# A change to a kernel

A Trainium2 kernel in raw Bass. Each change is traced through the code before it is run; then its result is given, and at the end why.

## The inputs

From the reference program:

~~~python
D_MODEL = 1024
BATCH = 1
SEQ = 256
DEPTH = 2
N_MEM = 256
D_FF = 2816
EPS = 1e-6
GLA_HEADS = 4
GLA_DK = D_MODEL // 2 // GLA_HEADS
GLA_DV = D_MODEL // GLA_HEADS
GLA_GATE_RANK = 16
GLA_GATE_TAU = 16.0
GLA_CHUNK = 64
MLA_HEADS = 8
MLA_Q_RANK = 384
MLA_KV_RANK = 256
MLA_NOPE = 128
MLA_ROPE = 64
MLA_DV = 128
ROPE_BASE = 10000.0
Q_BLOCK = 128
MEM_HEADS = 4
MEM_DH = 128
MEM_Q_WIDTH = MEM_HEADS * MEM_DH
MIX_WIDTH = D_MODEL + MEM_Q_WIDTH
GLA_WIDTHS = (GLA_HEADS * GLA_DK, GLA_HEADS * GLA_DK, GLA_HEADS * GLA_DV,
              GLA_GATE_RANK, GLA_HEADS * GLA_DV, MEM_Q_WIDTH)
GLA_IN = sum(GLA_WIDTHS)
GLA_SPLITS = tuple(int(c) for c in np.cumsum(GLA_WIDTHS)[:-1])
MLA_WIDTHS = (MLA_Q_RANK, MLA_KV_RANK, MLA_ROPE, MEM_Q_WIDTH)
MLA_IN = sum(MLA_WIDTHS)
MLA_SPLITS = tuple(int(c) for c in np.cumsum(MLA_WIDTHS)[:-1])
N_GLA = (DEPTH + 1) // 2
N_MLA = DEPTH // 2
HEAD_DIM = 64
N_TOK_HEADS = 12
N_KV_HEADS = 3
GQA_GROUP = N_TOK_HEADS // N_KV_HEADS
def setup_inputs(seed=0):
    out = dict(first_inputs(seed))
    for name, value in second_inputs(seed + 1).items():
        if name != "x":
            out[name + "_2"] = value
    return out
def setup_inputs(seed=0):
    import zlib
    import numpy as np
    out = dict(_drawn_inputs(seed))
    spreads = {}
    factors = {'ffn1_norm': 2.892,
     'ffn2_norm': 3.92,
     'mem_norm': 8.0,
     'memq_norm': 8.0,
     'memk_norm': 8.0,
     'gla_out_norm': 4.428,
     'mla_q_norm': 8.0,
     'mla_kv_norm': 7.179,
     'mla_qn_norm': 8.0,
     'mla_qr_norm': 8.0,
     'mla_kn_norm': 8.0,
     'mla_kr_norm': 8.0,
     'mem_norm_g_2': 6.487,
     'g_mix_post_2': 20.883,
     'attn_sink_2': 64.0,
     'qk_norm_g_2': 38.906,
     'g_ffn_pre_2': 10.334,
     'g_ffn_post_2': 22.27}
    for name, (base, spread) in spreads.items():
        noise = np.random.default_rng([zlib.crc32(name.encode()), seed]).standard_normal(out[name].shape)
        drawn = base * np.exp(spread * noise) if base else spread * noise
        out[name] = __import__('jax').numpy.asarray(drawn.astype(out[name].dtype))
    for name, factor in factors.items():
        out[name] = (out[name] * factor).astype(out[name].dtype)
    return out
~~~

## The kernel

This version passes the check below. Parts that the changes do not touch are left out, as marked.

~~~python
from contextlib import ExitStack
import numpy as np
import concourse.bass as bass
from concourse import mybir
ALU = mybir.AluOpType
ACT = mybir.ActivationFunctionType
F32 = mybir.dt.float32
F32R = mybir.dt.float32r
U32 = mybir.dt.uint32
AX_X = mybir.AxisListType.X
P = 128
S = 256
TT = S // P
D = 1024
KD = D // P
# ... lines 16 to 19 left out
NB = 4
RAW, RING, LEAD = 3, 6, 3
GH, GDK, GDV, GC, GTAU, GRANK = 4, 128, 256, 64, 16.0, 16
MH, NOPE, ROPE, MDV, QR, KVR = 8, 128, 64, 128, 384, 256
XH, XD = 4, 128
CW = QR + KVR + ROPE
QH, KH, HD = 12, 3, 64
# ... lines 27 to 32 stand in the diff
    return np.cos(ang), np.sin(ang)
# ... lines 34 to 41 left out
    cc, sc = rotation(pos % 64, HD // 2, 10000.0)
# ... lines 43 to 88 left out
    at, col, index = {}, 0, {"act": 0, "dve": 0}
# ... lines 90 to 94 left out
STAT, STAT_W = statistics()
# ... lines 96 to 116 left out
        self.w, self.units, self.turn = w, [], {}
    def rows(self, m, per=1):
        k, c = m.shape
        tiles = m.reshape(k // P, P, c)
# ... lines 121 to 125 left out
    def columns(self, m):
        u = np.zeros((P, KD, P), np.float32)
        u[:, :, :m.shape[1]] = m.reshape(KD, P, -1).transpose(1, 0, 2)
        self.units.append(u.reshape(P, UNIT))
    def norm(self, *_):
        pass
# ... lines 132 to 184 left out
def build(nc, units, x_in, mem_in, mem2_in, const_in, gain_in, row_in, alpha_in, post_in, out):
    NU = units.shape[0]
    with ExitStack() as ctx:
        def sb(name, shape, dt=F32):
            return ctx.enter_context(nc.sbuf_tensor(name, shape, dt))
        def sem(name):
            return ctx.enter_context(nc.semaphore(name))
        ps = ctx.enter_context(nc.psum_tensor("ps", [P, 8, 512], F32))
        ps_y = ps[:, 0:4, :].rearrange("p (t j) c -> p t (j c)", t=TT)
# ... lines 194 to 197 left out
        rows = sb("rows", [P, TT, D])
        junk = sb("junk", [P, D])
        act_hi = sb("act_hi", [P, 12, S], F32R)
        act_lo = sb("act_lo", [P, 12, S], F32R)
        sil = sb("sil", [P, 2, S])
        hid = sb("hid", [P, 2, S])
# ... lines 204 to 206 left out
        prob = sb("prob", [P, NB, TT, S])
        probT = sb("probT", [P, 2, TT, S])
        kmT = sb("kmT", [P, 4, S])
        vm = sb("vm", [P, TT, 512])
# ... lines 211 to 216 stand in the diff
        row = sb("row", [P, ROW_W])
        alpha = sb("alpha", [GRANK, 512])
        lowT = sb("lowT", [GRANK, S])
        decay = sb("decay", [P, 4 * GH])
        sums = sb("sums", [P, STAT_W])
# ... lines 222 to 227 stand in the diff
        es = sb("es", [P, NB, TT])
# ... lines 229 to 231 left out
        ident = c_("ident")
        def a_(at, n):
            return arena[:, at:at + n]
        def stat(name, t=rstd):
            _, _, _, col, cols, _ = STAT[name]
            return t[:, col:col + cols]
        raw_landed = [sem(f"raw_landed{n}") for n in range(RAW)]
        x_landed = sem("x_landed")
# ... lines 240 to 244 left out
        unit_used = sem("unit_used")
        ss_act = sem("ss_act")
        ss_dve = sem("ss_dve")
        mean_ready = sem("mean_ready")
        rstd_ready = sem("rstd_ready")
        half_ready = sem("half_ready")
        rows_ready = sem("rows_ready")
        turned = sem("turned")
        turn_hi = sem("turn_hi")
        turn_taken = sem("turn_taken")
# ... lines 255 to 260 stand in the diff
        hid_lo_ready = sem("hid_lo_ready")
# ... lines 262 to 275 left out
        junked = sem("junked")
        out_landed = sem("out_landed")
        block = ctx.enter_context(nc.Block())
        G_Q, G_K, G_A, G_B, G_C, G_QI, G_KJ, G_QX, G_KD, G_V = (1024 * n for n in range(10))
        G_KDT, G_S, G_STATE, G_R = 0, 1024, 2048, 5120
        M_QN, M_QR, M_KN, M_KR, M_C, M_Q = 0, 2048, 3072, 5120, 5376, 6784
        B_P, B_QT, B_KD, B_KT = 0, 2816, 4352, 5120
# ... lines 283 to 285 left out
        g_v, g_r = arena3(G_V, TT, 1024), arena3(G_R, TT, 1024)
# ... lines 287 to 289 left out
        m_c = arena3(M_C, TT, CW)
        m_q = arena3(M_Q, TT, MH * (NOPE + ROPE))
        m_kv = arena3(M_Q, TT, MH * (NOPE + MDV))
        m_qnT, m_qrT, m_knT, m_krT = (arena3(M_QN, MH, S), arena3(M_QR, MH // 2, S), arena3(M_KN, MH, S),
                                      a_(M_KR, S))
        b_p, b_qT, b_kT = arena3(B_P, TT, INW), arena3(B_QT, QH // 2, S), arena3(B_KT, KH, S)
# ... lines 296 to 335 left out
        def turn_tiles(src, n, width=P):
            return [[src[:, t, k * width:(k + 1) * width] for t in range(TT)] for k in range(n)]
        @block.sync
        def _(sp):
# ... lines 340 to 344 left out
            for u in range(RING):
                if u >= RAW:
                    sp.wait_ge(lo_ready, u - RAW + 1)
                load(u, u % RAW)
            loops = NU // RING - 1
            with sp.Fori(1, loops + 1) as i:
                for k in range(RING):
                    sp.wait_ge(lo_ready, i * RING + (k - RAW + 1))
                    sp.dma_start(raw[:, k % RAW, :],
                                 units[bass.ds(i * RING + k, 1)].rearrange("o p c -> p (o c)")
                                 ).then_inc(raw_landed[k % RAW], 16)
# ... lines 356 to 363 stand in the diff
            class Stages:
                posts = xs = 0
                def stats(self, *names):
                    for name in names:
                        n, index, who, col, cols, mean = STAT[name]
                        pool.wait_ge(ss_act if who == "act" else ss_dve, index)
                        nc.gpsimd.tensor_scalar(means[:, col:col + cols], sums[:, col:col + cols], 1.0 / mean, EPS,
                                                ALU.mult, ALU.add).then_inc(mean_ready, 1)
                        pool.wait_ge(mean_ready, n)
                        nc.gpsimd.tensor_tensor(rstd[:, col:col + cols], means[:, col:col + cols],
                                                minus_half[:, 0:cols], ALU.pow).then_inc(rstd_ready, 1)
                def load_memory(self, src):
                    pool.dma_start(mem_rows, src).then_inc(mem_landed, 16)
                def norm_beside_memory(self, name, _g, _k, m):
                    self.stats(name)
                def norm(self, name, *_):
# ... lines 380 to 385 stand in the diff
                def end(self, end):
                    if end.startswith(("post", "fpost")):
                        pool.wait_ge(x_ready, self.xs)
                        pool.dma_start(gpost[:], post_in[self.posts:self.posts + 1, :].partition_broadcast(P)
# ... lines 390 to 396 stand in the diff
                    self.stats("memk1", "cq", "ckv", "kr", "qn", "qr", "kn")
# ... lines 398 to 401 left out
                def out(self, _n, end):
                    self.end(end)
                def gqa(self, b):
# ... lines 405 to 413 stand in the diff
            act.dma_start(row[:], row_in.partition_broadcast(P)).then_inc(params_landed, 16)
            act.dma_start(alpha[:], alpha_in).then_inc(params_landed, 16)
# ... lines 416 to 423 stand in the diff
                    act.wait_ge(act_step, self.steps)
                def projected(self, n):
                    self.used += n
                    act.wait_ge(unit_used, self.used)
                def split(self, n):
                    for _ in range(n):
                        u = self.u
                        if u >= NU:
                            return
                        act.wait_ge(raw_landed[u % RAW], 16 * (u // RAW + 1))
                        if u >= RING:
                            act.wait_ge(unit_used, u - RING + 1)
                        nc.scalar.activation(whi[:, u % RING, :], raw[:, u % RAW, :], ACT.Copy).then_inc(hi_ready, 1)
                        self.u += 1
# ... lines 438 to 446 left out
                def squares(self, name, src):
                    for t, s_ in enumerate(src):
                        n, col = STAT[name][1], STAT[name][3]
                        self.square(s_, sums[:, col + t:col + t + 1], t == len(src) - 1)
                def square(self, src, total_, last):
                    if self.junked:
                        act.wait_ge(junked, self.junked)
                    ins = nc.scalar.activation(junk[:, 0:src.shape[-1]], src, ACT.Square, accum_out=total_)
                    ins.then_inc(junked, 1)
                    self.junked += 1
# ... lines 457 to 477 stand in the diff
                    self.squares(name, [x[:, t, :] for t in range(TT)])
                    self.split(4)
# ... lines 480 to 500 left out
                        self.take_hi(range(at, at + 4), 4)
# ... lines 502 to 518 stand in the diff
                    def two_chunks(i, left=RING):
                        for cc in range(2):
                            for k3 in range(3):
                                if 3 * cc + k3 >= left:
                                    continue
                                u = u0 + 3 * cc + k3
                                act.wait_ge(raw_landed[u % RAW], i * (16 * RING // RAW) + 16 * (u // RAW + 1))
# ... lines 526 to 532 stand in the diff
                    for i in range(loops, (CH - 2) // 2):
                        two_chunks(i, NU - u0 - i * RING)
# ... lines 535 to 540 left out
                    self.end(end)
# ... lines 542 to 549 stand in the diff
                    self.end(end)
                def gla(self):
                    self.split(9)
                    self.projected(9)
                    nc.scalar.activation(a_(G_Q, 1024), ps[:, 0:2, :].rearrange("p a b -> p (a b)"), ACT.Copy,
                                         scale=GDK ** -0.5).then_inc(evac_act, 1)
# ... lines 556 to 563 left out
                    for dst, src, sc in ((G_QI, G_A, 1), (G_KJ, G_A, -1), (G_QX, G_B, 1), (G_KD, G_C, 1)):
                        nc.scalar.activation(a_(dst, 1024), a_(src, 1024), ACT.Exp,
                                             scale=sc / GTAU).then_inc(gla_act, 1)
                    self.projected(8)
# ... lines 568 to 575 stand in the diff
                    for t in range(TT):
# ... lines 577 to 581 left out
                    self.take_hi([at + k % 2 for k in range(KD)], 0)
# ... lines 583 to 613 stand in the diff
                    n, base = len(jobs), self.jobs
                    for s in range(n + 5):
                        if 1 <= s <= n:
                            j, job = s - 1, jobs[s - 1]
                            act.wait_ge(top_ready, base + j + 1)
# ... lines 619 to 642 left out
        def _(dve):
            V = nc.vector
            class Stages:
                u = used = g = th = ea = xs = gu = jobs = rr = steps = posts = 0
                def step(self, ins):
                    ins.then_inc(dve_step, 1)
                    self.steps += 1
                    dve.wait_ge(dve_step, self.steps)
# ... lines 651 to 653 left out
                def split(self, n):
                    for _ in range(n):
                        u = self.u
                        if u >= NU:
                            return
                        dve.wait_ge(hi_ready, u + 1)
                        V.tensor_tensor(wlo[:, u % RING, :], raw[:, u % RAW, :], whi[:, u % RING, :].bitcast(F32),
                                        ALU.subtract).then_inc(lo_ready, 1)
                        self.u += 1
# ... lines 663 to 674 left out
                def take(self, dsts):
                    for pair in pairs(dsts):
                        self.g += 1
                        dve.wait_ge(turned, self.g)
                        for n, (d, col) in enumerate(pair):
                            src = ps[:, 6 + (self.g - 1) % 2, n * S:(n + 1) * S]
                            if col is None:
                                ins = V.tensor_copy(d, src)
                            else:
                                ins = V.tensor_scalar(d, src, gain[:, col:col + 1], None, ALU.mult)
                        ins.then_inc(turn_taken, 1)
                def scaled(self, name, src):
                    n, _, _, col, _, _ = STAT[name]
                    dve.wait_ge(rstd_ready, n)
# ... lines 689 to 703 stand in the diff
                    n, _, _, col, cols, _ = STAT[name]
# ... lines 705 to 745 left out
                def ffn(self, name, g, k, end, m=None):
# ... lines 747 to 768 stand in the diff
                    u0 = self.u
                    def two_chunks(i, left=RING):
                        for cc in range(2):
                            for k3 in range(3):
                                u = u0 + 3 * cc + k3
                                if 3 * cc + k3 < left:
                                    dve.wait_ge(hi_ready, i * RING + (u + 1))
                                    V.tensor_tensor(wlo[:, u % RING, :], raw[:, u % RAW, :],
                                                    whi[:, u % RING, :].bitcast(F32),
# ... lines 778 to 783 stand in the diff
                        two_chunks(i)
# ... lines 785 to 794 left out
                def end(self, end):
                    dve.wait_ge(unit_used, self.used)
                    if self.xs == 0:
# ... lines 798 to 824 stand in the diff
                    self.end(end)
                def gla(self):
# ... lines 827 to 829 left out
                    V.tensor_copy(lowT[:], ps[0:GRANK, 4, 0:S]).then_inc(gla_dve, 1)
                    V.tensor_copy(a_(G_K, 1024), ps[:, 2:4, :].rearrange("p a b -> p (a b)")).then_inc(evac_dve, 1)
# ... lines 832 to 873 left out
                    for n in range(3):
                        dve.wait_ge(gla_pe, 3 + n)
                        for h in range(GH):
                            if n == 0:
                                ins = V.tensor_copy(g_state[:, h, 0, :], u4[:, h, :])
                            else:
                                ins = V.scalar_tensor_tensor(out=g_state[:, h, n, :], in0=g_state[:, h, n - 1, :],
                                                             scalar=decay[:, 4 * h + n:4 * h + n + 1],
# ... lines 882 to 889 stand in the diff
                    for t in range(TT):
# ... lines 891 to 904 left out
                def rotate(self, v, heads, half, cos, sin):
# ... lines 906 to 912 left out
                    self.step(V.tensor_tensor(d_, v[:, :, 1, :], cb, ALU.mult))
                    V.tensor_tensor(v[:, :, 0, :], a, b, ALU.subtract)
# ... lines 915 to 923 stand in the diff
                        for t in range(TT):
                            ins = V.tensor_scalar(rows[:, t, a:b], m_c[:, t, a:b], rstd[:, col + t:col + t + 1],
                                                  None, ALU.mult)
# ... lines 927 to 934 stand in the diff
# ... lines 935 to 939 left out
                    n, _, _, col, _, _ = STAT["kr"]
# ... lines 941 to 955 left out
                    self.step(ins)
                    V.tensor_copy(m_c[:, 1, 0:512], rows[:, 1, 0:512]).then_inc(rows_ready, 1)
# ... lines 958 to 965 stand in the diff
                    self.scale_heads("kn", kn, kn, MH, NOPE).then_inc(rows_ready, 1)
# ... lines 967 to 976 stand in the diff
# ... lines 977 to 1002 left out
                def attention(self, jobs):
                    n, base = len(jobs), self.jobs
                    for s in range(n + 5):
# ... lines 1006 to 1017 left out
                                V.tensor_scalar(top[:, j % NB, :], inv[:, j % NB, :], -job["scale"], None,
                                                ALU.mult).then_inc(top_ready, 1)
                            else:
                                self.step(V.tensor_scalar(inv[:, j % NB, :], inv[:, j % NB, :], job["scale"], job["sink"],
                                                          ALU.mult, ALU.max))
# ... lines 1023 to 1035 left out
                        if s >= 5:
                            j, job = s - 5, jobs[s - 5]
                            a, m = job["rows"]
                            dve.wait_ge(head_hi, base + j + 1)
# ... lines 1040 to 1044 left out
        @block.tensor
# ... lines 1046 to 1052 stand in the diff
                    self.u += 1
                    return u % RING
                def banks_free(self):
                    if self.ea:
                        pe.wait_ge(evac_act, self.ea)
                    if self.ed:
                        pe.wait_ge(evac_dve, self.ed)
                    if self.xs:
                        pe.wait_ge(x_ready, self.xs)
                def turn(self, tiles):
                    for pair in pairs(tiles):
                        self.g += 1
                        if self.g > 2:
                            pe.wait_ge(turn_taken, self.g - 2)
                        for n, tile in enumerate(pair):
                            for t in range(TT):
                                at = n * S + t * P
                                ins = T.transpose(ps[:, 6 + (self.g - 1) % 2, at:at + P], tile[t], ident)
                        ins.then_inc(turned, 1)
                def ready_rows(self, n):
                    self.rr += n
# ... lines 1074 to 1082 stand in the diff
                    pieces = [(a, min(width, a + 512)) for a in range(0, width, 512)]
                    for k in range(n_kt):
                        if k in between:
                            between[k]()
                        if k % per == 0:
                            slot = self.unit()
                        w0 = (k % per) * width
                        first, last = k == 0, k == n_kt - 1
                        for t in range(TT):
                            tok = slice(t * P, (t + 1) * P)
                            hi, lo = act_hi[:, kt0 + k, tok], act_lo[:, kt0 + k, tok]
                            for a_part, w_part, s0, s1 in ((hi, whi, True, False), (hi, wlo, False, False),
                                                           (lo, whi, False, True)):
                                for j, (a, b) in enumerate(pieces):
                                    ins = T.matmul(ps[:, 2 * t + j, 0:b - a], a_part,
                                                   w_part[:, slot, w0 + a:w0 + b],
                                                   start=first and s0, stop=last and s1)
                        if k % per == per - 1 or last:
                            ins.then_inc(unit_used, 1)
# ... lines 1102 to 1127 left out
                def ffn(self, name, g, k_, end, m=None):
                    if self.u == 0:
# ... lines 1130 to 1147 stand in the diff
                        for t in range(TT):
                            tok = slice(t * P, (t + 1) * P)
                            for h_part, w_part, s0, s1 in ((hid_hi, whi, True, False), (hid_hi, wlo, False, False),
                                                           (hid_lo, whi, False, True)):
                                for j in range(2):
                                    ins = T.matmul(ps[:, 2 * t + j, :], h_part[:, c % 2, tok],
                                                   w_part[:, slot, j * 512:(j + 1) * 512],
# ... lines 1155 to 1162 stand in the diff
                    u += 5
# ... lines 1164 to 1170 stand in the diff
                    if m is not None:
                        self.turn_memory(m, 1)
# ... lines 1173 to 1187 stand in the diff
                    for m in range(2 * GH + 1):
                        slot = self.unit()
                        out_ = ps[:, m // 2, (m % 2) * S:(m % 2 + 1) * S]
# ... lines 1191 to 1257 left out
                def mla(self):
# ... lines 1259 to 1278 left out
                    self.ready_rows(1)
# ... lines 1280 to 1285 stand in the diff
                        self.memory_keys(2)
                    self.project(KD, INW - 1024, 2)
# ... lines 1288 to 1294 left out
                def attention(self, jobs):
# ... lines 1296 to 1298 left out
                    for s in range(n + 4):
# ... lines 1300 to 1318 left out
                        if s >= 4:
                            j, job = s - 4, jobs[s - 4]
                            pe.wait_ge(probT_ready, base + j + 1)
                            if j >= 2:
                                pe.wait_ge(head_lo, base + j - 1)
                            a, m = job["rows"]
                            for k in range(TT):
                                ins = T.matmul(head_out(j, a, m), job["v"][k], probT[:, j % 2, k, :],
                                               start=k == 0, stop=k == TT - 1)
# ... lines 1328 to 1334 stand in the diff
def kernel(**inputs):
# ... lines 1336 to 1345 left out
    rows = np.concatenate([w["mla_qr_norm"].ravel(), w["mla_kr_norm"].ravel(), w["qk_norm_g_2"].ravel(),
                           w["attn_sink_2"].ravel()])[None]
# ... lines 1348 to 1362 left out
~~~

## The check

Each version is built for the chip and then run in the instruction-level simulator with its race detector on. The run must end, and the outputs must be finite and agree with the reference within bounds. A version can fail by a data race, a semaphore race, a deadlock, NaN or inf, wrong values, a read of memory that it has not written, or a refusal by the build. The simulator fills memory that was never written with NaN and refuses most reads of bytes that still belong to an earlier tile.

## Change 1, to the kernel above

~~~diff
--- before.py
+++ after.py
@@ -27,6 +27,7 @@
 QW, KW, MW = QH * HD, KH * HD, 4 * HD
 INW = QW + 2 * KW + MW
 MASKED = -1e30
+HALF = [slice(0, 512), slice(512, D)]
 def rotation(pos, dims, theta):
     inv = (1.0 / theta ** (np.arange(0, dims, 2, dtype=np.float32) / np.float32(dims))).astype(np.float32)
     ang = pos.astype(np.float32)[:, None] * inv[None, :]
@@ -211,6 +212,9 @@
         qm = sb("qm", [P, TT, 512])
         km = qm
         qmT = sb("qmT", [P, 4, S])
+        diag = prob[:, 0].rearrange("p t s -> p (t s)")[:, 0:S]
+        inv_rms = prob[:, 1, 0, :]
+        scaled = prob[:, 2:4]
         gpost = sb("gpost", [P, D])
         const = sb("const", [P, CONST_W])
         gain = sb("gain", [P, GAIN_W])
@@ -222,6 +226,7 @@
         means = sb("means", [P, STAT_W])
         rstd = sb("rstd", [P, STAT_W])
         minus_half = sb("minus_half", [P, 32])
+        ones = sb("ones", [P, P])
         top = sb("top", [P, NB, TT])
         total = sb("total", [P, NB, TT])
         inv = sb("inv", [P, NB, TT])
@@ -255,6 +260,10 @@
         evac_act = sem("evac_act")
         evac_dve = sem("evac_dve")
         x_ready = sem("x_ready")
+        diag_ready = sem("diag_ready")
+        scaled_ready = sem("scaled_ready")
+        post_row = sem("post_row")
+        post_square = sem("post_square")
         sil_ready = sem("sil_ready")
         hid_ready = sem("hid_ready")
         hid_hi_ready = sem("hid_hi_ready")
@@ -356,8 +365,13 @@
             for u in range((loops + 1) * RING, NU):
                 sp.wait_ge(lo_ready, u - RAW + 1)
                 load(u, u % RAW)
+            for n in range(2):
+                sp.wait_ge(x_ready, XS - 1 + n)
+                sp.dma_start(out[:, :, HALF[n]], x[:, :, HALF[n]]).then_inc(out_landed, 16)
+            sp.wait_ge(out_landed, 32)
         @block.gpsimd
         def _(pool):
+            nc.gpsimd.memset(ones[:], 1.0)
             nc.gpsimd.memset(minus_half[:], -0.5).then_inc(half_ready, 1)
             pool.wait_ge(half_ready, 1)
             pool.dma_start(mem_rows, mem_in).then_inc(mem_landed, 16)
@@ -380,6 +394,11 @@
                     self.stats(name)
                 def ffn(self, name, _g, _k, end, m=None):
                     self.stats(name)
+                    pool.wait_ge(rstd_ready, STAT[name][0])
+                    r = stat(name)
+                    for t in range(TT):
+                        ins = nc.gpsimd.tensor_scalar(diag[:, t * P:(t + 1) * P], ident, r[:, t:t + 1], None, ALU.mult)
+                    ins.then_inc(diag_ready, 1)
                     if m is not None:
                         self.stats(f"mem{m}")
                     self.end(end)
@@ -390,7 +409,7 @@
                                        ).then_inc(post_landed, 16)
                         self.posts += 1
                         self.stats(end)
-                    self.xs += 1
+                    self.xs += 2
                 def gla(self):
                     self.stats("memk0", "gla")
                 def mla(self):
@@ -405,9 +424,6 @@
                     if b == 1:
                         self.stats("bqk")
             model(Stages())
-            pool.wait_ge(x_ready, XS)
-            pool.dma_start(out, x[:]).then_inc(out_landed, 16)
-            pool.wait_ge(out_landed, 16)
         @block.scalar
         def _(act):
             act.dma_start(const[:, P:], const_in[:, P:]).then_inc(params_landed, 16)
@@ -416,8 +432,7 @@
             class Stages:
                 u = used = 0
                 g = th = 0
-                pd = xs = gu = hd = rs = jobs = mems = steps = 0
-                junked = 0
+                xs = gu = jobs = steps = junked = posts = 0
                 def step(self, ins):
                     ins.then_inc(act_step, 1)
                     self.steps += 1
@@ -457,21 +472,19 @@
                     if last:
                         act.wait_ge(junked, self.junked)
                         nc.scalar.nop().then_inc(ss_act, 1)
-                def norm(self, name, g, k, src=None):
-                    if src is None:
-                        src = x
-                        if self.xs:
-                            act.wait_ge(x_ready, self.xs)
-                        else:
-                            act.wait_ge(x_landed, 16)
-                    self.squares(name, [src[:, t, :] for t in range(TT)])
+                def norm(self, name, g, k):
                     at = GAIN_AT[g] + k
                     self.take_hi(range(at, at + KD), 0)
-                def project(self, units_, dst, width):
+                    self.squares(name, [x[:, t, :] for t in range(TT)])
+                def project(self, units_, dst, name=None):
                     self.split(units_)
                     self.projected(units_)
+                    scale = 1.0
+                    if name is not None:
+                        act.wait_ge(rstd_ready, STAT[name][0])
+                        scale = stat(name)[:, 0:1]
                     for a, b, d in dst:
-                        ins = nc.scalar.activation(d[:, 0, :], ps_y[:, 0, a:b], ACT.Copy)
+                        ins = nc.scalar.activation(d[:, 0, :], ps_y[:, 0, a:b], ACT.Copy, scale=scale)
                     ins.then_inc(evac_act, 1)
                 def norm_beside_memory(self, name, g, k, m):
                     act.wait_ge(x_ready, self.xs)
@@ -502,17 +515,17 @@
                 def ffn(self, name, g, k, end, m=None):
                     if self.u == 0:
                         act.wait_ge(params_landed, 80)
-                    self.norm(name, g, k)
                     if self.u == 0:
                         self.split(LEAD)
-                    def chunk(c, i, i2, base, used):
-                        act.wait_ge(unit_used, i * RING + used)
-                        nc.scalar.activation(sil[:, c % 2, :], ps[:, 4 + c % 2, 0:S], ACT.Silu).then_inc(sil_ready, 1)
+                    self.norm(name, g, k)
+                    def chunk(c, i2, base):
+                        act.wait_ge(scaled_ready, base + 1 + i2)
+                        nc.scalar.activation(sil[:, c % 2, :], scaled[:, c % 2, 0, :], ACT.Silu).then_inc(sil_ready, 1)
                         act.wait_ge(hid_ready, base + 1 + i2)
                         nc.scalar.activation(hid_hi[:, c % 2, :], hid[:, c % 2, :], ACT.Copy).then_inc(hid_hi_ready, 1)
                     for c in range(2):
                         self.split(2 + c)
-                        chunk(c, 0, 0, self.gu + c, self.used + 2 + 2 * c)
+                        chunk(c, 0, self.gu + c)
                         if c == 1 and m is not None:
                             self.turn_memory(m, 0)
                     u0 = self.u
@@ -526,7 +539,7 @@
                                 act.wait_ge(unit_used, i * RING + (u - RING + 1))
                                 nc.scalar.activation(whi[:, u % RING, :], raw[:, u % RAW, :],
                                                      ACT.Copy).then_inc(hi_ready, 1)
-                            chunk(cc, i, i * 2, self.gu + 2 + cc, self.used + 5 + 3 * cc + 2)
+                            chunk(cc, i * 2, self.gu + 2 + cc)
                     loops = min((CH - 2) // 2, (NU - u0) // RING)
                     with act.Fori(0, loops) as i:
                         two_chunks(i)
@@ -542,8 +555,15 @@
                 def end(self, end):
                     if end.startswith(("post", "fpost")):
                         act.wait_ge(unit_used, self.used)
-                        self.squares(end, [ps_y[:, t, :] for t in range(TT)])
-                    self.xs += 1
+                        _, _, _, col, _, _ = STAT[end]
+                        for t in range(TT):
+                            act.wait_ge(*((junked, self.junked) if t == 0 else (post_row, self.posts + 1)))
+                            nc.scalar.activation(junk[:], ps_y[:, t, :], ACT.Square,
+                                                 accum_out=sums[:, col + t:col + t + 1]).then_inc(post_square, 1)
+                            act.wait_ge(post_square, 2 * self.posts + t + 1)
+                        nc.scalar.nop().then_inc(ss_act, 1)
+                        self.posts += 1
+                    self.xs += 2
                 def out(self, n, end):
                     self.split(n)
                     self.used += n
@@ -568,8 +588,8 @@
                     nc.scalar.activation(g_v[:, 0, :], ps_y[:, 0, :], ACT.Copy).then_inc(evac_act, 1)
                     self.memory_keys(0)
                     self.g += 2
-                    self.project(8, [(0, 1024, g_r)], 1024)
-                    self.project(4, [(0, 512, qm)], 512)
+                    self.project(8, [(0, 1024, g_r)])
+                    self.project(4, [(0, 512, qm)])
                     act.wait_ge(evac_dve, self.pd_dve())
                     nc.scalar.activation(a_(G_R, 2048), a_(G_R, 2048), ACT.Silu).then_inc(gla_act, 1)
                     act.wait_ge(gla_pe, 6)
@@ -583,31 +603,32 @@
                 def pd_dve(self):
                     return EVAC_DVE_GLA
                 def mla(self):
-                    self.project(8, [(0, CW, m_c)], CW)
+                    self.project(8, [(0, CW, m_c)])
                     self.memory_keys(1)
                     act.wait_ge(evac_dve, EVAC_DVE_C)
                     act.wait_ge(evac_act, EVAC_DVE_C)
                     self.squares("cq", [m_c[:, t, 0:QR] for t in range(TT)])
                     self.squares("ckv", [m_c[:, t, QR:QR + KVR] for t in range(TT)])
                     self.squares("kr", [m_c[:, t, QR + KVR:] for t in range(TT)])
-                    self.project(4, [(0, 512, qm)], 512)
+                    self.project(4, [(0, 512, qm)])
                     self.take_hi([GAIN_AT["mla_q_norm"] + k for k in range(3)]
                                  + [GAIN_AT["mla_kv_norm"] + k for k in range(2)], 0)
-                    self.project(3, [(0, 1024, m_q[:, :, 0:1024])], 1024)
-                    self.project(2, [(0, 512, m_q[:, :, 1024:1536])], 512)
+                    self.project(3, [(0, 1024, m_q[:, :, 0:1024])])
+                    self.project(2, [(0, 512, m_q[:, :, 1024:1536])])
                     self.g += 4 + 2 + 1
-                    self.project(2, [(0, 1024, m_kv[:, :, 0:1024])], 1024)
-                    self.project(2, [(0, 1024, m_kv[:, :, 1024:2048])], 1024)
+                    self.project(2, [(0, 1024, m_kv[:, :, 0:1024])])
+                    self.project(2, [(0, 1024, m_kv[:, :, 1024:2048])])
                     self.g += 4
                     self.attention(mla_jobs())
                 def memory_heads(self, i):
                     self.g += 2
                     self.attention(memory_jobs(i))
                 def gqa(self, b):
-                    self.project(8, [(0, 1024, b_p[:, :, 0:1024])], 1024)
+                    rms = "pre1" if b == 1 else None
+                    self.project(8, [(0, 1024, b_p[:, :, 0:1024])], rms)
                     if b == 0:
                         self.memory_keys(2)
-                    self.project(4, [(0, INW - 1024, b_p[:, :, 1024:INW])], INW - 1024)
+                    self.project(4, [(0, INW - 1024, b_p[:, :, 1024:INW])], rms)
                     self.g += 3 + 2 + 1
                     self.attention(gqa_jobs(b))
                 def attention(self, jobs):
@@ -689,15 +710,19 @@
                     for t in range(TT):
                         V.tensor_scalar(rows[:, t, 0:src.shape[-1]], src[:, t, :], rstd[:, col + t:col + t + 1], None,
                                         ALU.mult).then_inc(rows_ready, 1)
-                def norm(self, name, g, k, src=None):
-                    self.scaled(name, x if src is None else src)
+                def norm(self, name, g, k):
                     at = GAIN_AT[g] + k
                     self.take_lo(range(at, at + KD), 0)
-                def project(self, units_, dst, width):
+                def project(self, units_, dst, name=None):
                     self.split(units_)
                     self.projected(units_)
+                    if name is not None:
+                        dve.wait_ge(rstd_ready, STAT[name][0])
                     for a, b, d in dst:
-                        ins = V.tensor_copy(d[:, 1, :], ps_y[:, 1, a:b])
+                        if name is None:
+                            ins = V.tensor_copy(d[:, 1, :], ps_y[:, 1, a:b])
+                        else:
+                            ins = V.tensor_scalar(d[:, 1, :], ps_y[:, 1, a:b], stat(name)[:, 1:2], None, ALU.mult)
                     ins.then_inc(evac_dve, 1)
                     self.ea += 1
                 def square_sums(self, name, src, heads, width, tmp):
@@ -747,22 +772,31 @@
                     if self.u == 0:
                         dve.wait_ge(params_landed, 80)
                         dve.wait_ge(x_landed, 16)
-                    self.norm(name, g, k)
                     if self.u == 0:
                         self.split(LEAD)
+                    self.norm(name, g, k)
                     def hidden(c, i2, base):
                         dve.wait_ge(sil_ready, base + 1 + i2)
-                        V.tensor_tensor(hid[:, c % 2, :], sil[:, c % 2, :], ps[:, 4 + c % 2, S:2 * S],
+                        V.tensor_tensor(hid[:, c % 2, :], sil[:, c % 2, :], scaled[:, c % 2, 1, :],
                                         ALU.mult).then_inc(hid_ready, 1)
+                    def scale(c, i, i2, base, used):
+                        dve.wait_ge(unit_used, i * RING + used)
+                        V.tensor_tensor(scaled[:, c % 2], ps[:, 4 + c % 2, :].rearrange("p (e s) -> p e s", e=2),
+                                        inv_rms.unsqueeze(1).to_broadcast([P, 2, S]), ALU.mult
+                                        ).then_inc(scaled_ready, 1)
                     def low(c, i2, base):
                         dve.wait_ge(hid_hi_ready, base + 1 + i2)
                         V.tensor_tensor(hid_lo[:, c % 2, :], hid[:, c % 2, :], hid_hi[:, c % 2, :].bitcast(F32),
                                         ALU.subtract).then_inc(hid_lo_ready, 1)
                     self.split(2)
+                    self.take([(inv_rms, None)])
+                    scale(0, 0, 0, self.gu, self.used + 2)
+                    self.split(1)
                     hidden(0, 0, self.gu)
                     self.split(1)
                     low(0, 0, self.gu)
-                    self.split(2)
+                    scale(1, 0, 0, self.gu + 1, self.used + 4)
+                    self.split(1)
                     hidden(1, 0, self.gu + 1)
                     if m is not None:
                         self.turn_memory(m, 0)
@@ -778,6 +812,8 @@
                                                     ALU.subtract).then_inc(lo_ready, 1)
                                 if k3 == 0:
                                     low(cc + 1, i * 2, self.gu + 1 + cc)
+                                if k3 == 1:
+                                    scale(cc, i, i * 2, self.gu + 2 + cc, self.used + 7 + 3 * cc)
                             hidden(cc, i * 2, self.gu + 2 + cc)
                     loops = min((CH - 2) // 2, (NU - u0) // RING)
                     with dve.Fori(0, loops) as i:
@@ -798,27 +834,24 @@
                         dve.wait_ge(x_landed, 16)
                     if end.startswith(("post", "fpost")):
                         n, _, _, col, _, _ = STAT[end]
-                        dve.wait_ge(rstd_ready, n)
                         self.posts += 1
                         dve.wait_ge(post_landed, 16 * self.posts)
-                        for t in range(TT):
-                            ins = V.scalar_tensor_tensor(out=rows[:, t, :], in0=ps_y[:, t, :],
-                                                         scalar=rstd[:, col + t:col + t + 1], in1=gpost[:],
-                                                         op0=ALU.mult, op1=ALU.mult)
-                        ins.then_inc(evac_dve, 1)
-                        self.ea_dve_wait()
-                        ins = V.tensor_tensor(x[:], x[:], rows[:], ALU.add)
+                        V.tensor_tensor(rows[:, 1, :], ps_y[:, 1, :], gpost[:], ALU.mult).then_inc(post_row, 1)
+                        dve.wait_ge(post_square, 2 * self.posts - 1)
+                        self.step(V.tensor_tensor(rows[:, 0, :], ps_y[:, 0, :], gpost[:], ALU.mult))
+                        dve.wait_ge(rstd_ready, n)
+                        for h in HALF:
+                            for t in range(TT):
+                                ins = V.scalar_tensor_tensor(out=x[:, t, h], in0=rows[:, t, h],
+                                                             scalar=rstd[:, col + t:col + t + 1], in1=x[:, t, h],
+                                                             op0=ALU.mult, op1=ALU.add)
+                            ins.then_inc(x_ready, 1)
                     else:
-                        ins = V.scalar_tensor_tensor(out=x[:], in0=ps_y, scalar=0.5 if end == "half" else 1.0,
-                                                     in1=x[:], op0=ALU.mult, op1=ALU.add)
-                        ins.then_inc(x_ready, 1)
-                        self.xs += 1
-                        return
-                    ins.then_inc(x_ready, 1)
-                    self.xs += 1
-                evs = 0
-                def ea_dve_wait(self):
-                    self.step(V.nop() if False else V.memset(inv[:, 0, 0:1], 0.0))
+                        for h in HALF:
+                            V.scalar_tensor_tensor(out=x[:, :, h], in0=ps_y[:, :, h],
+                                                   scalar=0.5 if end == "half" else 1.0, in1=x[:, :, h],
+                                                   op0=ALU.mult, op1=ALU.add).then_inc(x_ready, 1)
+                    self.xs += 2
                 def out(self, n, end):
                     self.split(n)
                     self.used += n
@@ -882,8 +915,8 @@
                                                              in1=u4[:, h, :], op0=ALU.mult, op1=ALU.add)
                         ins.then_inc(gla_dve, 1)
                         dve.wait_ge(gla_dve, 9 + n)
-                    self.project(8, [(0, 1024, g_r)], 1024)
-                    self.project(4, [(0, 512, qm)], 512)
+                    self.project(8, [(0, 1024, g_r)])
+                    self.project(4, [(0, 512, qm)])
                     dve.wait_ge(gla_act, 6)
                     n, _, _, col, _, _ = STAT["gla"]
                     dve.wait_ge(rstd_ready, n)
@@ -915,9 +948,9 @@
                     self.step(V.tensor_tensor(v[:, :, 1, :], c_2, d_, ALU.add))
                 def mla(self):
                     self.norm_memory_keys(1)
-                    self.project(8, [(0, CW, m_c)], CW)
+                    self.project(8, [(0, CW, m_c)])
                     self.memory_keys(1)
-                    self.project(4, [(0, 512, qm)], 512)
+                    self.project(4, [(0, 512, qm)])
                     for name, a, b in (("cq", 0, QR), ("ckv", QR, QR + KVR)):
                         n, _, _, col, _, _ = STAT[name]
                         dve.wait_ge(rstd_ready, n)
@@ -927,8 +960,8 @@
                     ins.then_inc(rows_ready, 1)
                     self.take_lo([GAIN_AT["mla_q_norm"] + k for k in range(3)]
                                  + [GAIN_AT["mla_kv_norm"] + k for k in range(2)], 0)
-                    self.project(3, [(0, 1024, m_q[:, :, 0:1024])], 1024)
-                    self.project(2, [(0, 512, m_q[:, :, 1024:1536])], 512)
+                    self.project(3, [(0, 1024, m_q[:, :, 0:1024])])
+                    self.project(2, [(0, 512, m_q[:, :, 1024:1536])])
                     dve.wait_ge(evac_act, self.ea)
                     q4 = m_q.rearrange("p t (h w) -> p t h w", h=MH)
                     qn, qr = q4[:, :, :, 0:NOPE], q4[:, :, :, NOPE:]
@@ -958,8 +991,8 @@
                     self.take([(m_qnT[:, h, :], GAIN_AT["mla_qn_norm"]) for h in range(MH)])
                     self.take([(m_qrT[:, h, :], None) for h in range(MH // 2)])
                     self.take([(m_krT, None)])
-                    self.project(2, [(0, 1024, m_kv[:, :, 0:1024])], 1024)
-                    self.project(2, [(0, 1024, m_kv[:, :, 1024:2048])], 1024)
+                    self.project(2, [(0, 1024, m_kv[:, :, 0:1024])])
+                    self.project(2, [(0, 1024, m_kv[:, :, 1024:2048])])
                     dve.wait_ge(evac_act, self.ea)
                     kn = m_kv.rearrange("p t (h w) -> p t h w", h=MH)[:, :, :, 0:NOPE]
                     self.square_sums("kn", kn, MH, NOPE, rows)
@@ -967,10 +1000,11 @@
                     self.take([(m_knT[:, h, :], GAIN_AT["mla_kn_norm"]) for h in range(MH)])
                     self.attention(mla_jobs())
                 def gqa(self, b):
-                    self.project(8, [(0, 1024, b_p[:, :, 0:1024])], 1024)
+                    rms = "pre1" if b == 1 else None
+                    self.project(8, [(0, 1024, b_p[:, :, 0:1024])], rms)
                     if b == 0:
                         self.memory_keys(2)
-                    self.project(4, [(0, INW - 1024, b_p[:, :, 1024:INW])], INW - 1024)
+                    self.project(4, [(0, INW - 1024, b_p[:, :, 1024:INW])], rms)
                     dve.wait_ge(evac_act, self.ea)
                     H = QH + KH
                     qk = b_p[:, :, 0:H * HD].rearrange("p t (h w) -> p t h w", h=H)
@@ -1046,7 +1080,7 @@
         def _(pe):
             T = nc.tensor
             class Stages:
-                u = g = pd = ea = ed = xs = gu = jobs = rr = 0
+                u = g = ea = ed = xs = gu = jobs = rr = diags = 0
                 def unit(self):
                     u = self.u
                     pe.wait_ge(lo_ready, u + 1)
@@ -1074,9 +1108,19 @@
                     pe.wait_ge(rows_ready, self.rr)
                 def all_taken(self):
                     pe.wait_ge(turn_taken, self.g)
-                def norm(self, name, g, k, src=None):
-                    self.ready_rows(2)
-                    self.turn(turn_tiles(rows, KD))
+                def norm(self, name, g, k):
+                    def half(n):
+                        if self.xs:
+                            pe.wait_ge(x_ready, self.xs - 1 + n)
+                        else:
+                            pe.wait_ge(x_landed, 16)
+                    tiles = turn_tiles(x, KD)
+                    half(0)
+                    self.turn(tiles[0:4])
+                    half(1)
+                    self.turn(tiles[4:6])
+                def norm_last(self):
+                    self.turn(turn_tiles(x, KD)[6:8])
                 def project(self, n_kt, width, per=1, kt0=0, between={}):
                     self.banks_free()
                     self.all_taken()
@@ -1130,18 +1174,31 @@
                         pe.wait_ge(params_landed, 80)
                     self.norm(name, g, k_)
                     self.banks_free()
-                    self.all_taken()
-                    def columns(slot, out_, last_inc=None):
+                    def columns(slot, out_, first=False):
                         for k in range(KD):
+                            if first:
+                                if k == 2:
+                                    self.norm_last()
+                                if k % 2 == 0:
+                                    pe.wait_ge(turn_taken, turned0 + k // 2 + 1)
                             w = slice(k * P, (k + 1) * P)
                             T.matmul(out_, whi[:, slot, w], act_hi[:, k, :], start=k == 0, stop=False)
                             T.matmul(out_, whi[:, slot, w], act_lo[:, k, :], start=False, stop=False)
                             ins = T.matmul(out_, wlo[:, slot, w], act_hi[:, k, :], start=False, stop=k == KD - 1)
                         return ins
-                    def gate_up(c, slots, i, waits):
+                    turned0 = self.g - 3
+                    self.diags += 1
+                    def gate_up(c, slots, i, waits, first=False):
                         for n, slot in enumerate(slots):
                             pe.wait_ge(lo_ready, waits[n] + i * RING)
-                            columns(slot, ps[:, 4 + c % 2, n * S:(n + 1) * S]).then_inc(unit_used, 1)
+                            if first and n == 1 and c == 1:
+                                pe.wait_ge(diag_ready, self.diags)
+                                self.g += 1
+                                pe.wait_ge(turn_taken, self.g - 2)
+                                T.matmul(ps[:, 6 + (self.g - 1) % 2, 0:S], ones[:], diag, start=True, stop=True
+                                         ).then_inc(turned, 1)
+                            columns(slot, ps[:, 4 + c % 2, n * S:(n + 1) * S], first and c == 0 and n == 0
+                                    ).then_inc(unit_used, 1)
                     def down(c, slot, i, wait, base, first=False, last=False):
                         pe.wait_ge(hid_lo_ready, base + i * 2)
                         pe.wait_ge(lo_ready, wait + i * RING)
@@ -1155,8 +1212,8 @@
                                                    start=first and s0, stop=last and s1)
                         ins.then_inc(unit_used, 1)
                     u, gu = self.u, self.gu
-                    gate_up(0, [u % RING, (u + 1) % RING], 0, [u + 1, u + 2])
-                    gate_up(1, [(u + 2) % RING, (u + 3) % RING], 0, [u + 3, u + 4])
+                    gate_up(0, [u % RING, (u + 1) % RING], 0, [u + 1, u + 2], first=True)
+                    gate_up(1, [(u + 2) % RING, (u + 3) % RING], 0, [u + 3, u + 4], first=True)
                     down(0, (u + 4) % RING, 0, u + 5, gu + 1, first=True)
                     if m is not None:
                         self.turn_memory(m, 0)
@@ -1164,7 +1221,7 @@
                     with pe.Fori(0, (CH - 2) // 2) as i:
                         for cc in range(2):
                             v = u + 3 * cc
-                            pe.wait_ge(hid_ready, gu + cc + 1 + i * 2)
+                            pe.wait_ge(scaled_ready, gu + cc + 1 + i * 2)
                             gate_up(cc, [v % RING, (v + 1) % RING], i, [v + 1, v + 2])
                             down(cc + 1, (v + 2) % RING, i, v + 3, gu + 2 + cc)
                     u += 3 * (CH - 2)
@@ -1173,15 +1230,11 @@
                     down(CH - 1, u % RING, 0, u + 1, gu + CH, last=True)
                     self.u = u + 1
                     self.gu += CH
-                    self.xs += 1
-                    if end != "half":
-                        self.ed += 1
+                    self.xs += 2
                 def out(self, n, end):
                     pe.wait_ge(head_lo, self.jobs)
                     self.project(n, 1024)
-                    self.xs += 1
-                    if end != "add":
-                        self.ed += 1
+                    self.xs += 2
                 def gla(self):
                     self.banks_free()
                     self.all_taken()
@@ -1280,6 +1333,8 @@
                     self.turn([[m_kv[:, t, h * 256:h * 256 + NOPE] for t in range(TT)] for h in range(MH)])
                     self.attention(mla_jobs())
                 def gqa(self, b):
+                    if b == 1:
+                        self.norm_last()
                     self.project(KD, 1024)
                     self.evacs(1, 1)
                     if b == 0:
@@ -1328,7 +1383,7 @@
                             ins.then_inc(head_done, 1)
                     self.jobs += n
             model(Stages())
-XS = 10
+XS = 20
 EVAC_DVE_GLA = 5
 EVAC_DVE_C = 7
 EVAC_ACT_GLA = 2
~~~

### Trace

1. Hunks, in the diff's order.
- HALF: slices of D, 0:512 and 512:1024.
- Views on `prob`: `diag` (slot 0), `inv_rms` (slot 1), `scaled` (slots 2 and 3). New tensor `ones`, 512 bytes per partition.
- Four new semaphores: `diag_ready`, `scaled_ready`, `post_row`, `post_square`.
- Sync: the output leaves in two DMAs behind `x_ready` XS-1 and XS.
- Pool: `ones` memset, `diag` built in `ffn`, `xs += 2`, old output DMA gone.
- Act: `norm` takes before it squares, `project` gains a scale, `chunk` reads `scaled`, `end` alternates with DVE over banks 0-3.
- DVE: `norm` no longer writes `rows`; new `take([(inv_rms, None)])` and `scale`; `end` writes x in halves and gives no `evac_dve`.
- PE: `norm` transposes x directly, `norm_last` turns pair 4, `gate_up` adds a ones-by-diag matmul into bank 6 or 7 with `turned`.
- XS goes from 10 to 20.

2. Is the algebra right? `diag[:, t*P + j]` is `ident[:, j] * r[:, t]`. The matmul with `ones` sums over partitions and gives r of token t*P+j on every row. `scale` multiplies gate and up by it, and for gqa b=1 `project` multiplies by `stat("pre1")` per token. Moving the row scale past a linear product is exact in algebra.

3. Views: `scaled[:, c % 2]` is [P, 2, S], matching the rearranged bank of 512 fp32. `diag` is `prob[:, 0, 0, :]`, and `inv_rms` is in slot 1. The three are disjoint. `ones` is written before the `minus_half` memset on Pool. Could a Pool core still be writing it when PE reads? Each core finishes its share in sequence, and completion joins all eight, so `half_ready` covers it; `diag_ready` comes later still.

4. `diag` reads `ident`. Pool has passed `ss_act`, given by Act after `act.wait_ge(params_landed, 80)`. The loads of the first P columns of `const` are left out, so which semaphore they raise cannot be read here.

5. Post ends, first one. Act squares banks 0-1, raises `post_square` to 1. DVE reads banks 2-3, raises `post_row` to 1. Act waits `post_row` 1 before banks 2-3; DVE has `posts` = 1 and waits `post_square` 1 before banks 0-1. Second: Act waits 2, DVE waits 3. The two engines never share a bank, and each waits on something the other gives unconditionally.

6. Halves of x. PE waits `xs - 1` before tiles 0-3 (columns 0:512) and `xs` before tiles 4-5. DVE raises `x_ready` once per half with both t written. With ten ends the total is 20; sync waits 19 and 20. These counts agree.

7. Removed `evac_dve` in `end`: PE's `ed += 1` went with it. `EVAC_DVE_GLA` = 5 counts K, v, memory keys, g_r and qm, before any post end, so that constant stands.

8. Could pair 4 hang? Let G be PE's turn count at entry. `norm` makes G+1..G+3, so `turned0` = G. At k=2 `norm_last` makes G+4 after `turn_taken` G+2, then waits G+2, G+3, G+4 at k=2, 4, 6. Act's `take_hi` sits ahead of `split(2)`, but LEAD units are already split (the u=0 case moved before `norm`). Progress holds.

9. Bank 4/5 reuse: `gate_up` for chunk 2+cc waits `scaled_ready` gu+cc+1+2i. For i=0, cc=0 that is gu+1, chunk 0's read. At i=5, cc=1 it is gu+12, chunk 11's read, before chunk 13 reuses the bank. Correct.

10. The extra turn. PE, at c=1 n=1: `self.g += 1`, `pe.wait_ge(turn_taken, self.g - 2)`, matmul into `ps[:, 6 + (self.g - 1) % 2, 0:S]`, `.then_inc(turned, 1)`. That is turn G+5. DVE counts it through `take`, which does `self.g += 1`. Does Act count it? Act keeps its own `g`: it writes `self.g += 2` in `memory_heads`, `self.g += 3 + 2 + 1` in gqa and `self.g += 4 + 2 + 1` in mla for turns that only DVE takes. Every changed line of Act's `ffn` was checked: `split(LEAD)` moved, `chunk` rewritten, two calls changed. None adds to `g`. Unprinted Act lines are unchanged, and their count was right when this turn did not exist. `take_hi(range(at, at+KD), 0)` still accounts for four pairs. So Act leaves the first ffn at G+4 plus any memory turns, one short of PE and DVE.

11. Follow the next Act take, with no memory between: G=0, PE and DVE at 5, Act at 4. The next x pairs are turns 6, 7, 8. Act's first take is its number 5. The body of `take_hi` is left out, but the skipped-turn additions only make sense if `g` selects the `turned` value and the bank. `turned` >= 5 was met by the ones matmul, and number 5 is bank 6. Turn 6 is in bank 7, so Act reads inv_rms or what follows it in bank 6.

12. Does anything hold PE off that bank? Turn 7 goes to bank 6 and PE waits only `turn_taken` 5, which DVE gave when it took inv_rms. Act's mistaken read comes with no wait on turn 7, and PE's write has no wait on that read. Hence Act reads bank 6 while PE may transpose into it. If `m` is given, the same occurs inside the ffn: Act takes memory tiles one turn early, with PE's turn G+7 gated by `turn_taken` G+5 alone.

13. Might `turn_hi` restore the order? It is raised by Act after its read and leads DVE to `turn_taken`. It would order turn 8 behind Act's first read at the earliest; turn 7 needs only the acknowledgement for turn 5, already given. Not closed. The PSUM page of the Trainium skill makes a TensorE write and a ScalarE read of one bank and quadrant at once a collision.

14. Values: Act's high part would come from the wrong turn, and DVE's low part would absorb the difference from the right one, with the lo-by-lo product missing. So numbers would suffer too, but the unordered bank access is met earlier. Each later ffn widens the offset by one.

15. Ranking: the missed turn in Act's count is certain once a take follows the first ffn, and shows as an unordered PE write against an Act read in bank 6 or 7. Wrong values are second; a hang is unlikely, since Act's waits are too low, not too high. The forecast is a data race.

Verdict before the run: it fails with a data race (chance of passing: 8 in 100).

### Result

The version failed with a data race.

~~~text
RaceCondition: Single-core race (core 0)
READ(prob) without proper synchronization with prior op WRITE(prob) which is DVE instruction #14, but this READ is only synchronized with DVE instructions through #12.
Prior Instruction I-2011 : DVE TensorCopy wait:S[turned]>=5 out=[dt.float32@prob_set+512:[[2048, 128], [1, 256]]] in=[dt.float32@ps_set+3072:[[4096, 128], [1, 256]]]  update:S[turn_taken]++1
Current Instruction I-2013 : DVE TensorTensor wait:S[unit_used]>=2 out=[dt.float32@prob_set+1024:[[2048, 128], [1, 512]]] in=[dt.float32@ps_set+2048:[[4096, 128], [1, 512]], dt.float32@prob_set+512:[[2048, 128], [0, 2], [1, 256]]] op=AluOpType.mult  update:S[scaled_ready]++1
~~~

## Trying a fix

The message names two DVE instructions. Prior I-2011, the `tensor_copy` of `self.take([(inv_rms, None)])`, waits `turned` >= 5, writes `prob` slot 1 and raises `turn_taken`. Current I-2013, the first `scale`, reads that slot as its second input. It waits only `unit_used` >= 2, which PE gave before turn 5. DVE has therefore observed itself through #12, not #14, and `split(1)` comes later. The new `take`/`scale` pair needs a same-engine completion wait. `turn_taken` at DVE's `self.g` supplies it without another semaphore and covers every later read of `inv_rms`.

The turn slip of steps 10 to 12 is a separate one: Act's `ffn` takes four x pairs but never counts the fifth turn. `self.g += 1` after `norm` mends it, before any memory turn.

~~~diff
--- before.py
+++ after.py
@@ -519,4 +519,5 @@
                         self.split(LEAD)
                     self.norm(name, g, k)
+                    self.g += 1
                     def chunk(c, i2, base):
                         act.wait_ge(scaled_ready, base + 1 + i2)
@@ -791,4 +792,5 @@
                     self.split(2)
                     self.take([(inv_rms, None)])
+                    dve.wait_ge(turn_taken, self.g)
                     scale(0, 0, 0, self.gu, self.used + 2)
                     self.split(1)
~~~

The copy's own increment brings `turn_taken` to DVE's `self.g`, 5 in the first ffn, so the wait ends and orders `scale` after the write. It cannot hang if the left-out `take_lo` raises `turn_taken` once per pair, as PE's waits require. Act then enters later takes with the same turn number as PE and DVE, memory turns included. The remaining risk is the left-out `take_hi` and a further ordering fault that this early stop hid. Chance of passing: 77 in 100.

The patched version deadlocked.

~~~text
DeadlockException: Deadlock detected!
simulate(): machine quiescent with 28 timeline(s) still parked — deadlock:
  core 0 I-142: parked on SemWait { wait: SyncWait { sync_type: semaphore, id: 110, ant_name: Some("ss_act"), wait_mode: sem_ge_imm, wait_value: Some(2), wait_reg: None }, receive_overhead_ns: 35 }
  core 0 I-144: parked on DeviceAcquire { device: Engine { engine: Pool, component: WAIT_STAGE }, role: OTHER, parts: DeviceParts { mask: 65535, mode: 0 } }
  core 0 I-146: parked on DeviceAcquire { device: Engine { engine: Pool, component: WAIT_STAGE }, role: OTHER, parts: DeviceParts { mask: 65535, mode: 0 } }
  core 0 I-148: parked on DeviceAcquire { device: Engine { engine: Pool, component: WAIT_STAGE }, role: OTHER, parts: DeviceParts { mask: 65535, mode: 0 } }
[cut]
~~~

### A second try, on top of the first

The first fault is gone: the run now ends in a deadlock that the race's early stop hid. I-142 on Pool waits `ss_act` >= 2, likely the memory's squares. The other printed timelines are Pool's queue behind it, and the rest is cut.

Recounted for the first ffn: Act splits LEAD and then 2, so `hi_ready` stands at 5. `chunk(0)` waits `hid_ready` 1 before `split(3)`. DVE also splits 3 and 2, but the change put `self.split(1)` before `hidden(0, 0, self.gu)`. That split waits `hi_ready` 6, so each engine waits for the other. Later ffns start with the same lead and likely repeat it.

This repair gives `hid_ready` before asking for the sixth unit. Swapping the two lines does so and keeps DVE's five splits.

~~~diff
--- before.py
+++ after.py
@@ -794,6 +794,6 @@
                     dve.wait_ge(turn_taken, self.g)
                     scale(0, 0, 0, self.gu, self.used + 2)
+                    hidden(0, 0, self.gu)
                     self.split(1)
-                    hidden(0, 0, self.gu)
                     self.split(1)
                     low(0, 0, self.gu)
~~~

After `scale(0)`, Act gives `sil_ready` 1 and DVE gives `hid_ready` 1. Act then finishes `chunk(0)` and splits units 5 to 7, which need only `lo_ready` 5 and `unit_used` 2. DVE's next two splits therefore proceed, then `low(0)` and `scale(1)`. The loop starts with both engines at eight units and recounts without a cycle. The risk is a fault later in the program, at left-out memory turns or the new post ends, which neither run has tested. Chance of passing: 76 in 100.

The patched version passed the check.

The run confirms that the race and the deadlock are gone and that outputs are within bounds; the patched version was not run on a chip. The patch cures both faults. It gives up the sixth unit's subtraction between `scale(0)` and `hidden(0)`, keeping the rest of the change. Alternatively, Act could split that unit before `chunk(0)`. No run tested `self.g += 1` alone, and its fit with the left-out `take_hi` rests on the trace's reading.

## Why change 1 failed

The rule comes from the message: being on the Vector engine does not order a read after a write. A wait on another engine's earlier progress cannot cover it. Before the change there was no `inv_rms`, and `hidden(0)` came before any further split.

Chip: the Trainium skill's VectorE page says the DRAIN does not make a same-engine read-after-write safe, but its stale cases are a scalar operand and a copy of the tail; harm here is unclear.

The trace in hindsight. The outcome was reached by a wrong cause: steps 10 to 15 blame Act's turn count, and no step tests the DVE's write and read of `inv_rms`. Step 3 only places that view.

Step 15, "a hang is unlikely, since Act's waits are too low, not too high": false, as the second try's count shows. Step 14, "the unordered bank access is met earlier", and step 15's ranking name an access behind that deadlock, so the failing version would not reach it.

The missed turn is real by the printed counts, and the patched version has `self.g += 1`. Steps 11 to 13 rested on the left-out body of `take_hi`, and step 4 on left-out loads. The runs do not settle the bank race.

To carry over. When a change makes one Vector instruction read what an earlier Vector instruction wrote, check for an explicit drain between them, or for a wait that is ordered after the writer's completion: on the increment of the writer or of a later Vector compute instruction, or on another engine's increment that comes after that engine has waited for the writer. A wait on another engine's earlier progress does not cover it. When splits are moved between waits, count units on both engines up to each handshake.
